# A change to a kernel

A Trainium2 kernel in raw Bass. Each change is traced through the code before it is run; then its result is given, and at the end why.

## The inputs

From the reference program:

~~~python
D_MODEL = 2048
BATCH = 1
SEQ = 256
DEPTH = 2
N_A_LAYERS = DEPTH // 2
N_B_LAYERS = DEPTH - N_A_LAYERS
S5_WIDTH = D_MODEL
S5_GROUP = 16
S5_GROUPS = S5_WIDTH // S5_GROUP
S5_STATE = 64
DT_MIN = 1e-3
DT_MAX = 1e-1
FOX_HEAD_DIM = 128
FOX_HEADS = D_MODEL // FOX_HEAD_DIM
FOX_WIDTH = FOX_HEADS * FOX_HEAD_DIM
Q_BLOCK = 128
RMS_EPS = 1e-6
NEG_INF = -1e30
F32 = jnp.float32
CHUNK = 64
EPS = 1e-6
NEG_INF_2 = -1e30
ROPE_BASE = 10000.0
RET_HEADS = 8
RET_DK = 128
RET_DV = 256
RET_QK_W = RET_HEADS * RET_DK
RET_V_W = RET_HEADS * RET_DV
MLA_HEADS = 16
MLA_Q_RANK = 512
MLA_KV_RANK = 512
MLA_NOPE = 128
MLA_ROPE = 64
MLA_DV = 128
MLA_V_W = MLA_HEADS * MLA_DV
N_BRANCH = 2
IN_SPLITS = (RET_QK_W, RET_QK_W, RET_V_W, RET_V_W, MLA_Q_RANK, MLA_KV_RANK, MLA_ROPE, MLA_V_W, N_BRANCH * D_MODEL)
D_IN = 2 * RET_QK_W + 2 * RET_V_W + MLA_Q_RANK + MLA_KV_RANK + MLA_ROPE + MLA_V_W + N_BRANCH * D_MODEL
_drawn_inputs = setup_inputs
def setup_inputs(seed=0):
    out = dict(first_inputs(seed))
    for name, value in second_inputs(seed + 1).items():
        if name != "x":
            out[name + "_2"] = value
    return out
def setup_inputs(seed=0):
    import zlib
    import numpy as np
    out = dict(_drawn_inputs(seed))
    spreads = {}
    factors = {'s5_a_re': 8.0,
     's5_b_glu': 8.0,
     'kv_norm': 3.648,
     'b_mod_2': 8.0,
     'g_norm_2': 8.0,
     'g_cq_2': 8.0,
     'g_ckv_2': 8.0,
     'w_uq_2': 5.787,
     'g_final_2': 2.82}
    for name, (base, spread) in spreads.items():
        noise = np.random.default_rng([zlib.crc32(name.encode()), seed]).standard_normal(out[name].shape)
        drawn = base * np.exp(spread * noise) if base else spread * noise
        out[name] = __import__('jax').numpy.asarray(drawn.astype(out[name].dtype))
    for name, factor in factors.items():
        out[name] = (out[name] * factor).astype(out[name].dtype)
    return out
~~~

## The kernel

This version passes the check below. Parts that the changes do not touch are left out, as marked.

~~~python
from contextlib import ExitStack
import math
import numpy as np
import concourse.bass as bass
from concourse import mybir
F32 = mybir.dt.float32
F32R = mybir.dt.float32r
I32 = mybir.dt.int32
ALU = mybir.AluOpType
ACT = mybir.ActivationFunctionType
AXX = mybir.AxisListType.X
P = 128
T = 256
D = 2048
KT = D // P
# ... lines 16 to 19 left out
TB = 64
NTB = T // TB
FOX_H, MLA_H, RET_H = 16, 16, 8
FOX_SCALE = 128 ** -0.5
MLA_SCALE = (128 + 64) ** -0.5
HG = 4
MLA_G = MLA_H // HG
BW = 2048
RAW, SPL = 4, 2
# ... lines 29 to 49 left out
JOBS, NBLOCKS = plan()
# ... lines 51 to 53 left out
VECS = ["norm_pre0", "norm_pre1", "norm_post0", "norm_post1", "kv_norm", "s5_d", "b_glu", "g_final",
# ... lines 55 to 87 left out
def hybrid_program(nc, x_t, wstream, modstream, vecs, s5_adt, s5_b, s5_c, fox_bf, positions,
                   eye, rope_inv, rope_swap, masks, decay, out):
    K = 1024
    BASE, TOP = 16512, 229344
    with ExitStack() as ctx:
        used = [BASE]
        def at(name, shape, dt, off):
            assert off + 4 * int(np.prod(shape[1:])) <= TOP, (name, off)
            return nc.alloc_sbuf_tensor_at(name, shape, dt, offset=off)
        def take(nbytes):
            o = used[0]
            used[0] += -(-nbytes // 32) * 32
            assert used[0] <= TOP, used[0]
            return o
# ... lines 102 to 109 left out
        whi = [at(f"whi{i}", [P, BW], F32R, o_hi + i * 8 * K) for i in range(SPL)]
        wlo = [at(f"wlo{i}", [P, BW], F32R, o_lo + i * 8 * K) for i in range(SPL)]
        modw = [at(f"modw{i}", [P, MODW], F32, o_mod + i * 4 * K) for i in range(2)]
        modacc = at("modacc", [P, MODW], F32, o_macc)
        w1, w2, w3 = (at(f"w{i + 1}", [P, KT, T], F32, o_w[i]) for i in range(3))
        stg = at("stg", [P, 2, 4, T], F32, o_stg)
        ident = at("ident", [P, P], F32, take(512))
        part = at("part", [P, P], F32, take(512))
# ... lines 118 to 124 stand in the diff
        gsc = at("gsc", [P, KT], F32, take(64))
        rstd = at("rstd", [P, T], F32, take(K))
        krope = at("krope", [P, T], F32, take(K))
        invf = at("invf", [P, 2], F32, take(32))
# ... lines 129 to 153 left out
        cqr = at("cqr", [P, 4, T], F32, o_cr)
        ckr = at("ckr", [P, 4, T], F32, o_cr + 4 * K)
        cqs = at("cqs", [P, 4, 2, T], F32R, o_h)
# ... lines 157 to 162 left out
        acc = [ctx.enter_context(nc.psum_tensor(f"acc{i}", [P, 512], F32)) for i in range(2)]
        bank = [ctx.enter_context(nc.psum_tensor(f"bank{i}", [P, 512], F32)) for i in range(6)]
# ... lines 165 to 167 left out
        def sem(name):
            if name not in sems:
                sems[name] = ctx.enter_context(nc.semaphore(name))
# ... lines 171 to 180 stand in the diff
            return ap2.rearrange("p (a m) -> p a m", a=1).to_broadcast([ap2.shape[0], n, ap2.shape[1]])
        def over(ap2, n):
            return ap2.rearrange("p (m a) -> p m a", a=1).to_broadcast([ap2.shape[0], ap2.shape[1], n])
        def tile(buf, i):
            if isinstance(i, int):
                return buf[:, i, :]
            return buf[:, bass.ds(i, 1), :].rearrange("p a t -> p (a t)")
# ... lines 188 to 193 left out
        def head_tile(g, t):
            if g % 2 == 0:
                return w1[:, t, :]
            return qkv_b[:, t, :] if t < 12 else w1[:, t + 2, :]
# ... lines 198 to 204 left out
        def blocks_of(eng, key, block, side=None, fresh=False):
            b0, _, nb, _ = JOBS[key]
# ... lines 207 to 223 left out
        def tiles_of(key, j, s):
            b0, t0, nb, per = JOBS[key]
            if per == 1:
                return [(j + t0, s + t0, j, 0)]
            before = sum(per[:s])
            return [(t0 + before + q, t0 + before + q, before + q, q) for q in range(per[s])]
# ... lines 230 to 238 left out
        def positive(j, n):
            return not isinstance(n, int) or n > 0
# ... lines 241 to 306 left out
        def _(act):
            link = linked(act, "act_step")
            def split_hi(n, s):
                slot = s % RAW
                act.wait_ge(raw_loaded[slot], n * 4 + (16 - 4 * slot))
                act.activation(whi[s % SPL][:, :], raw[slot][:, :], ACT.Copy).then_inc(w_hi_done, 1)
            def hi_piece(n, of, q):
                if q == 0:
                    act.wait_ge(raw_loaded[n % RAW], 16 * (n // RAW + 1))
# ... lines 316 to 332 stand in the diff
            def square_tile(name, buf, ready, n0):
                def side(j):
                    act.wait_ge(ready, n0 + j + 1)
                    if j >= 8:
                        act.wait_ge(sq_used, SQ_BEFORE[name] + j - 7)
                    act.activation(stg_tiles[:, j % 8, :], buf[:, j, :], ACT.Square).then_inc(sq_done, 1)
                return side
# ... lines 340 to 358 left out
            def attend_slot(a0, k, heads):
                if k + 1 < heads:
                    i, a = k + 1, a0 + k + 1
                    act.wait_ge(sem("att_max"), a + 1)
                    for n, (lo, hi) in enumerate(((0, 128), (128, 384))):
                        last = act.activation(smx[:, i % 2, lo:hi], smx[:, i % 2, lo:hi], ACT.Exp,
                                              bias=stat[:, i % 2, 2 + n:3 + n], accum_out=stat[:, i % 2, 4 + n:5 + n])
                    last.then_inc(sem("att_exp"), 1)
                if 0 <= k - 1 < heads:
                    i, a = k - 1, a0 + k - 1
                    act.wait_ge(sem("att_turned"), a + 1)
                    if a >= 2:
                        act.wait_ge(sem("att_out"), a - 1)
                    act.activation(ptx[:, i % 2, :], bank[2][:, 0:384], ACT.Copy)
                    act.activation(vtx[:, i % 2, :], bank[3][:, 0:256], ACT.Copy).then_inc(sem("att_copied"), 1)
# ... lines 374 to 387 left out
            for q in range(8):
                act.wait_ge(sem("b_turned"), q + 1)
                r, kt = divmod(q * 4, KT)
                act.activation(bt[r][:, kt:kt + 4, :], bank[q % 4][:, :].rearrange("p (a n) -> p a n", a=4), ACT.Copy
# ... lines 392 to 399 stand in the diff
                if b:
# ... lines 401 to 431 left out
            def glu_side(j):
                if j < 4:
                    if j >= 2:
                        act.wait_ge(sem("z_used"), j - 1)
# ... lines 436 to 445 stand in the diff
                    act.wait_ge(sq_used, SQ_BEFORE["mid"] + g - 1)
                act.wait_ge(sem("residual"), g + 1)
# ... lines 448 to 454 stand in the diff
                if j in (5, 7):
                    kind = (j - 5) // 2
# ... lines 457 to 464 stand in the diff
                    act.wait_ge(sem("forget_in"), 1)
                    link(act.activation(fcum[0:FOX_H, 1, :], fcum[0:FOX_H, 0, :], ACT.Abs))
                    act.activation(fcum[0:FOX_H, 1, :], fcum[0:FOX_H, 1, :], ACT.Exp, scale=-1.0).then_inc(sem("forget_exp"), 1)
# ... lines 468 to 474 stand in the diff
            attend_slot(0, -1, FOX_H)
            def z_gate(g):
                act.wait_ge(acc_summed, JOBS[(None, "foxz")][1] + 4 * g + 4)
                if g:
                    act.wait_ge(sem("silu_used"), g)
                act.activation(zsig[:, :, :], group(w1)(g), ACT.Sigmoid).then_inc(sem("silu_gate"), 1)
            def fox_side(j):
# ... lines 482 to 495 stand in the diff
                if l == 0:
# ... lines 497 to 503 left out
                    act.dma_start(dmat[:, :, :], decay).then_inc(sem("decay_loaded"), 16)
# ... lines 505 to 512 stand in the diff
                        act.wait_ge(sem("ret_turned"), r + 1)
                        if i >= 2:
# ... lines 515 to 521 stand in the diff
                        act.wait_ge(sem("gn_centred"), 4 * l + g + 1)
                        act.activation(stg_half(0), group(w2)(g), ACT.Square).then_inc(sem("gn_squared"), 1)
# ... lines 524 to 526 left out
                    if j % 4 == 2:
                        act.activation(group(w3)(g), group(w3)(g), ACT.Sigmoid).then_inc(sem("ga_gate"), 1)
                    if j == 15:
# ... lines 530 to 536 stand in the diff
                        act.wait_ge(sem("gn_normed"), 4 * l + 4)
# ... lines 538 to 544 stand in the diff
                        act.dma_start(away["gated_retention"], w2[:, :, :]).then_inc(sem("gated_away"), 16)
                    if j == 1:
                        squares(f"cq{l}", lambda g: cqr[:, :, :], lambda g: stg_half(0))
                    if j == 2:
# ... lines 549 to 556 stand in the diff
                    if j == 1:
                        root(f"ckv{l}")
                        split_x(f"ckv{l}", lambda g: ckr[:, :, :], cks, 0)
                    if j % 4 == 3:
                        g = j // 4
                        if g >= 2:
# ... lines 563 to 574 stand in the diff
                for g in range(4):
                    act.wait_ge(sem("att_stored"), a0 + 4 * g + 4)
                    act.activation(xs[:, 4 * g:4 * g + 4, 0, :], group(w2)(g), ACT.Copy).then_inc(x_hi_done, 1)
                def back_side(j):
                    if j < 4:
                        act.activation(group(w3)(j), group(w3)(j), ACT.Sigmoid).then_inc(sem("gb_gate"), 1)
                    if j == 0:
                        act.wait_ge(sem("gated_away"), 16 * (l + 1))
                        act.wait_ge(x_lo_done, SPLIT_BEFORE[f"mlagated{l}"] + 4)
# ... lines 584 to 600 stand in the diff
            link = linked(dve, "dve_step")
            def split_lo(n, s):
                dve.wait_ge(w_hi_done, n + 1)
                dve.tensor_tensor(out=wlo[s % SPL][:, :], in0=raw[s % RAW][:, :], in1=whi[s % SPL][:, :].bitcast(F32),
                                  op=ALU.subtract).then_inc(w_lo_done, 1)
            hi_pieces = [0]
            def lo_piece(n, of, q):
# ... lines 608 to 610 left out
                else:
                    dve.wait_ge(w_hi_done, n + 1)
                c = slice(q * BW // of, (q + 1) * BW // of)
                ins = dve.tensor_tensor(out=wlo[n % SPL][:, c], in0=raw[n % RAW][:, c], in1=whi[n % SPL][:, c].bitcast(F32),
# ... lines 615 to 621 stand in the diff
                    if mod:
                        dve.wait_ge(mod_reduced, 4 * mod)
                    dve.memset(modacc[:, :], 0.0).then_inc(mod_acc, 1)
                def one(j, s):
                    if mod is not None:
                        dve.wait_ge(mod_loaded[s % 2], j * 8 + (8 * (mod * MOD_STEPS - s % 2) + 16))
                        dve.wait_ge(mod_acc, j + (1 + (MOD_STEPS + 1) * mod))
                        dve.scalar_tensor_tensor(out=modacc[:, :], in0=modw[s % 2][:, :],
                                                 scalar=cact[:, bass.ds(j, 1)] if not isinstance(j, int) else cact[:, j:j + 1],
                                                 in1=modacc[:, :], op0=ALU.mult, op1=ALU.add).then_inc(mod_acc, 1)
                    piece, whole = pieces(key, j)
# ... lines 633 to 641 stand in the diff
                if mod is not None:
                    dve.wait_ge(mod_reduced, 4 * (mod + 1))
                    l, c = divmod(mod, MOD_CHUNKS)
                    b = VEC_AT[f"b_mod{l}"] + 8 * c
                    dve.tensor_tensor(out=modv[l][:, 8 * c:8 * c + 8], in0=bank[5][:, 0:8], in1=vec[:, b:b + 8],
                                      op=ALU.add).then_inc(mod_added, 1)
# ... lines 648 to 701 left out
            def rope(u, swapped, x, tmp, kind, n):
                dve.wait_ge(rope_swapped, u + 1)
                src = swapped.rearrange("p (a t) -> p a t", a=n)
                link(tt(tmp, src, bcast(trig[:, kind, 1, :], n), ALU.mult))
                link(tt(x, x, bcast(trig[:, kind, 0, :], n), ALU.mult))
                tt(x, x, tmp, ALU.add).then_inc(rope_done, 1)
            def attend_slot(a0, k, heads, scale, kind, finish):
                if k + 1 < heads:
                    i, a = k + 1, a0 + k + 1
                    dve.wait_ge(sem("att_scores"), a + 1)
                    if a >= 2:
                        dve.wait_ge(sem("att_turned"), a - 1)
                    link(dve.scalar_tensor_tensor(out=smx[:, i % 2, :], in0=bank[i % 2][:, 0:384], scalar=scale,
                                                  in1=mask[:, kind, :], op0=ALU.mult, op1=ALU.add))
                    dve.reduce_max(stat[:, i % 2, 0:1], smx[:, i % 2, 0:128], AXX)
                    link(dve.reduce_max(stat[:, i % 2, 1:2], smx[:, i % 2, 128:384], AXX))
                    dve.tensor_scalar(stat[:, i % 2, 2:4], stat[:, i % 2, 0:2], -1.0, None, ALU.mult).then_inc(sem("att_max"), 1)
                if 0 <= k < heads:
                    i, a = k, a0 + k
                    dve.wait_ge(sem("att_exp"), a + 1)
                    link(dve.reciprocal(stat[:, i % 2, 6:8], stat[:, i % 2, 4:6]))
                    dve.tensor_scalar(smx[:, i % 2, 0:128], smx[:, i % 2, 0:128], stat[:, i % 2, 6:7], None, ALU.mult)
                    dve.tensor_scalar(smx[:, i % 2, 128:384], smx[:, i % 2, 128:384], stat[:, i % 2, 7:8], None, ALU.mult
                                      ).then_inc(sem("att_probs"), 1)
                if 0 <= k - 2 < heads:
                    i, a = k - 2, a0 + k - 2
                    dve.wait_ge(sem("att_out"), a + 1)
                    finish(i, bank[4 + i % 2][:, 0:T]).then_inc(sem("att_stored"), 1)
# ... lines 730 to 774 left out
            tt(cact[:, :], cact[:, :], vec[:, VEC_AT["c"]:VEC_AT["c"] + KT], ALU.mult).then_inc(sem("cact_ready"), 1)
# ... lines 776 to 783 stand in the diff
                scanned = sem("s5_scanned")
# ... lines 785 to 823 left out
            def glu_side(j):
                if j < 4:
                    dve.wait_ge(sem("z_gate"), j + 1)
                    link(tt(stg_half(j), stg_half(j), group(w2)(j), ALU.mult))
                    tt(group(w1)(j), group(w1)(j), stg_half(j), ALU.mult).then_inc(sem("z_used"), 1)
                if j == 4:
# ... lines 830 to 848 stand in the diff
                    link(dve.tensor_copy(angs[0][:, :], posi[:, :]))
                if j in (4, 6):
                    kind = (j - 4) // 2
# ... lines 852 to 863 stand in the diff
                if j == 1:
# ... lines 865 to 867 left out
# ... lines 868 to 874 stand in the diff
                link(tt(gate, gate, z, ALU.mult))
                tt(x, x, gate, ALU.mult).then_inc(sem("silu_used"), 1)
            def fox_slot(k):
                attend_slot(0, k, FOX_H, 1.0, 0, lambda i, o: dve.tensor_copy(w3[:, i, :], o))
            def z_mul(g):
                dve.wait_ge(sem("att_stored"), 4 * g + 4)
                silu_mul(0, g, group(w1)(g), zsig[:, :, :], group(w3)(g))
            def fox_side(j):
                fox_slot(j)
# ... lines 884 to 897 stand in the diff
                silu0 = 4 + 8 * l
                mv = modv[l]
                link(dve.tensor_scalar(gsc[:, :], mv[:, KT:2 * KT], 1.0, None, ALU.add))
# ... lines 901 to 915 stand in the diff
                        r = RET_H * l + i
# ... lines 917 to 922 left out
                        tt(smx[:, i % 2, :], bank[i % 2][:, 0:384], dmat[:, i, :], ALU.mult).then_inc(sem("ret_decayed"), 1)
                        i -= 1
                    elif j < 15:
                        return
                    if i >= 0:
# ... lines 928 to 934 stand in the diff
# ... lines 935 to 940 left out
                    if j % 4 == 1:
                        dve.wait_ge(sem("gn_var"), n)
                        dve.tensor_scalar(vst, bank[1][:, :].rearrange("p (a t) -> p a t", a=2), EPS, None, ALU.add
                                          ).then_inc(sem("gn_eps"), 1)
                    if j % 4 == 2:
                        dve.wait_ge(sem("gn_root"), n)
# ... lines 947 to 961 stand in the diff
                    if j == 2:
                        rope(ROPE_L * l + 8, bank[4][:, 0:T], krope[:, :].rearrange("p (a t) -> p a t", a=1),
                             rstd[:, :].rearrange("p (a t) -> p a t", a=1), 1, 1)
                    if j % 4 == 3:
# ... lines 966 to 994 stand in the diff
                dve.wait_ge(acc_summed, JOBS[(l, "retproj")][1])
                def merge_side(j):
                    if j < 4:
                        dve.wait_ge(sem("gb_gate"), 4 * l + j + 1)
                        tt(group(w1)(j), group(w1)(j), group(w3)(j), ALU.mult).then_inc(sem("mla_weighed"), 1)
# ... lines 1000 to 1002 left out
                    if j >= 8:
                        t = 2 * (j - 8)
                        dve.wait_ge(acc_summed, JOBS[(l, "retproj")][1] + t + 2)
                        two = lambda b: b[:, t:t + 2, :]
                        link(tt(two(w3), two(w3), two(w2), ALU.mult))
                        ins = tt(two(w1), two(w1), two(w3), ALU.add)
                        if j % 2:
# ... lines 1010 to 1016 stand in the diff
                    split_x(f"merged{l}", group(w1), xs, g)
                dve.wait_ge(sem("residual_back"), 16 * (l + 1))
                def residual_side(j):
# ... lines 1020 to 1026 stand in the diff
                last = dve.scalar_tensor_tensor(out=w1[:, i, :], in0=h[:, i, :], scalar=vcol("g_final")(i), in1=rstd[:, :],
# ... lines 1028 to 1030 left out
        def _(pe):
            def project(key, x_split, fresh=None, cols=P, kts=KT, side=None, before_mod=None):
                b0 = JOBS[key][0]
                def one(j, s):
                    pe.wait_ge(w_lo_done, j + (b0 + 1))
                    w = (b0 + s) % SPL
                    for t, par, _, q in tiles_of(key, j, s):
                        if positive(j, t - 1):
                            pe.wait_ge(acc_summed, t - 1)
                        for k in range(kts):
# ... lines 1041 to 1050 stand in the diff
                    mod = MOD_JOBS.index(key)
                    pe.wait_ge(mod_acc, (MOD_STEPS + 1) * (mod + 1))
                    if before_mod:
                        pe.wait_ge(*before_mod)
                    for j in range(MODW // P):
                        for q in range(4):
                            rows = slice(32 * q, 32 * q + 32)
                            mm = pe.matmul(bank[5][rows, j:j + 1], modacc[:, j * P + 32 * q:j * P + 32 * q + 32], ones_1[:, :],
                                           start=True, stop=True)
                            if j == MODW // P - 1:
                                mm.then_inc(mod_reduced, 1)
            def sum_tile(name, j):
                pe.wait_ge(sq_done, SQ_BEFORE[name] + j + 1)
                pe.matmul(bank[0][:, 0:T], part[:, :], stg_tiles[:, j % 8, :], start=(j == 0), stop=(j == KT - 1),
                          skip_group_check=True).then_inc(sq_used, 1)
            def sum_side(name):
                return lambda j: sum_tile(name, j - 1) if j else None
            def rms(name, staging):
                n = NSQUARES[name]
                for g in range(n):
                    pe.wait_ge(sq_done, SQ_BEFORE[name] + g + 1)
                    for k in range(4):
                        mm = pe.matmul(bank[0][:, 0:T], part[:, :], staging(g)[:, k, :],
                                       start=(g == 0 and k == 0), stop=(g == n - 1 and k == 3))
                    mm.then_inc(sq_used, 1)
            def rope(swapped, x, kind):
                pe.matmul(swapped, swaps[:, kind, :], x, start=True, stop=True).then_inc(rope_swapped, 1)
            def attend_slot(a0, k, heads, scores, value):
                if k + 1 < heads:
                    i, a = k + 1, a0 + k + 1
                    if a >= 2:
                        pe.wait_ge(sem("att_max"), a - 1)
                    scores(i, bank[i % 2]).then_inc(sem("att_scores"), 1)
                if 0 <= k - 1 < heads:
                    i, a = k - 1, a0 + k - 1
                    if a:
                        pe.wait_ge(sem("att_copied"), a)
                    for m in range(2):
                        pe.transpose(bank[3][:, m * P:(m + 1) * P], value(i)[:, m * P:(m + 1) * P], ident[:, :])
                    pe.wait_ge(sem("att_probs"), a + 1)
                    for m in range(3):
                        mm = pe.transpose(bank[2][:, m * P:(m + 1) * P], smx[:, i % 2, m * P:(m + 1) * P], ident[:, :])
                    mm.then_inc(sem("att_turned"), 1)
                if 0 <= k - 2 < heads:
                    i, a = k - 2, a0 + k - 2
                    pe.wait_ge(sem("att_copied"), a + 1)
                    if a >= 2:
                        pe.wait_ge(sem("att_stored"), a - 1)
                    o = bank[4 + i % 2]
                    pe.matmul(o[:, 0:T], vtx[:, i % 2, 0:P], ptx[:, i % 2, 0:T], start=True, stop=False, skip_group_check=True)
                    pe.matmul(o[:, P:T], vtx[:, i % 2, P:T], ptx[:, i % 2, T:384], start=False, stop=True,
                              skip_group_check=True).then_inc(sem("att_out"), 1)
# ... lines 1103 to 1152 left out
            sum_tile("post0", KT - 1)
# ... lines 1154 to 1172 left out
            project((None, "foxz"), xs, side=fox_slot, before_mod=(sem("att_stored"), FOX_H - 2))
# ... lines 1174 to 1177 left out
            sum_tile("post1", KT - 1)
            for l in range(2):
# ... lines 1180 to 1231 left out
                project((l, "ga"), xs, side=ret_side, before_mod=(sem("ret_stored"), RET_H * (l + 1)))
# ... lines 1233 to 1258 left out
                a0 = FOX_H + MLA_H * l
                def mla_scores(i, b):
# ... lines 1261 to 1265 left out
                    for n, (lo, w) in enumerate(((0, P), (P, T))):
                        o = b[:, lo:lo + w]
                        pe.matmul(o, head_tile(g, m)[:, n * P:(n + 1) * P], head_tile(g, 6 + m)[:, 0:w], start=True, stop=False)
                        mm = pe.matmul(o, head_tile(g, 4 + m // 2)[half, n * P:(n + 1) * P], krope[half, 0:w], start=False, stop=True)
                    return mm
                mla_slot = lambda k: attend_slot(a0, k, MLA_H, mla_scores, lambda i: head_tile(i // HG, 10 + i % HG))
                for g in range(MLA_G):
                    project((l, f"uq{g}"), cqs, fresh=f"cq{l}" if g == 0 else None, kts=4)
                    def q_rope(j):
                        if j == 0:
                            pe.wait_ge(acc_summed, JOBS[(l, f"uq{g}")][1] + 6)
                            if g:
# ... lines 1278 to 1284 stand in the diff
                    mla_slot(k)
                project((l, "mlaproj"), xs, fresh=f"mlagated{l}", before_mod=(sem("att_stored"), a0 + MLA_H))
                project((l, "retproj"), xs, fresh=f"retgated{l}")
                nxt = "pre_l1" if l == 0 else "final"
# ... lines 1289 to 1344 left out
    cols = [col(parts[n]) for n in VECS] + [col(b_mod_2[0]), col(b_mod_2[1])]
# ... lines 1346 to 1363 left out
        rq, rk, rv, rg, cq, ckv, kr, mg, ga, gb = (w[:, cut[i]:cut[i + 1]] for i in range(10))
        stream += [blocks(m) for m in (rq, rk, rv, ga, rg, cq, ckv, np.concatenate([kr, kr], axis=1), mg)]
        uq = w_uq_2[l].reshape(512, MLA_H, 192)
        ukv = w_ukv_2[l].reshape(512, MLA_H, 256)
# ... lines 1368 to 1390 left out
~~~

## The check

Each version is built for the chip and then run in the instruction-level simulator with its race detector on. The run must end, and the outputs must be finite and agree with the reference within bounds. A version can fail by a data race, a semaphore race, a deadlock, NaN or inf, wrong values, a read of memory that it has not written, or a refusal by the build. The simulator fills memory that was never written with NaN and refuses most reads of bytes that still belong to an earlier tile.

## Change 1, to the kernel above

~~~diff
--- before.py
+++ after.py
@@ -118,7 +118,6 @@
         ones_1 = at("ones_1", [P, 1], F32, take(32))
         swaps = at("swaps", [P, 2, P], F32, take(1024))
         trig = at("trig", [P, 2, 2, T], F32, take(4 * K))
-        acctmp = at("acctmp", [P, 2, T], F32, take(2 * K))
         vec = at("vec", [P, NVEC], F32, take(4 * NVEC))
         modv = [at(f"modv{l}", [P, 48], F32, take(192)) for l in range(2)]
         cact = at("cact", [P, KT], F32, take(64))
@@ -171,10 +170,10 @@
             return sems[name]
         raw_loaded = [sem(f"raw_loaded{i}") for i in range(RAW)]
         mod_loaded = [sem(f"mod_loaded{i}") for i in range(2)]
-        (w_hi_done, w_lo_done, acc_done, acc_low_copied, acc_summed, mod_acc, mod_reduced, mod_added,
+        (w_hi_done, w_lo_done, acc_done, acc_summed, mod_acc, mod_reduced, mod_added,
          x_staged, x_hi_done, x_lo_done, sq_done, sq_used, ms_ready, ms_rooted, rstd_ready, params_loaded,
          s5_loaded, rope_swapped, rope_done) = map(sem, (
-             "w_hi_done", "w_lo_done", "acc_done", "acc_low_copied", "acc_summed", "mod_acc", "mod_reduced",
+             "w_hi_done", "w_lo_done", "acc_done", "acc_summed", "mod_acc", "mod_reduced",
              "mod_added", "x_staged", "x_hi_done", "x_lo_done", "sq_done", "sq_used", "ms_ready", "ms_rooted",
              "rstd_ready", "params_loaded", "s5_loaded", "rope_swapped", "rope_done"))
         def bcast(ap2, n):
@@ -316,17 +315,15 @@
                 c = slice(q * BW // of, (q + 1) * BW // of)
                 ins = act.activation(whi[n % SPL][:, c], raw[n % RAW][:, c], ACT.Copy)
                 ins.then_inc(w_hi_done if q == of - 1 else sem("w_hi_piece"), 1)
-            def project(key, side=None):
+            def project(key, dest, rows=P, side=None):
                 b0 = JOBS[key][0]
                 def one(j, s):
                     piece, whole = pieces(key, j)
-                    for t, par, _, q in tiles_of(key, j, s):
+                    for t, par, jt, q in tiles_of(key, j, s):
                         if piece:
                             hi_piece(*piece, q)
                         act.wait_ge(acc_done, t + 1)
-                        if positive(j, t - 1):
-                            act.wait_ge(acc_summed, t - 1)
-                        act.activation(acctmp[:, par % 2, :], acc[par % 2][:, T:2 * T], ACT.Copy).then_inc(acc_low_copied, 1)
+                        act.activation(dest(jt), acc[par % 2][0:rows, 0:T], ACT.Copy).then_inc(acc_summed, 1)
                     if whole and split_ahead(key, j):
                         split_hi(j + (b0 + SPL), b0 + s + SPL)
                 blocks_of(act, key, one, side)
@@ -392,8 +389,8 @@
                                ).then_inc(sem("bt_ready"), 1)
             act.wait_ge(sem("b_turned"), 8)
             split_x("pre0", stg_half, xs, 0)
-            project((None, "u"))
-            project((None, "z"))
+            project((None, "u"), lambda j: tile(w1, j))
+            project((None, "z"), lambda j: tile(w2, j))
             act.wait_ge(acc_done, 32)
             def gelu_act(b):
                 act.wait_ge(sem("s5_out"), 2 * (b + 1))
@@ -436,10 +433,10 @@
                     act.activation(stg_half(j), group(w2)(j), ACT.Sigmoid).then_inc(sem("z_gate"), 1)
                 elif j % 4 == 0:
                     glu_gate(j // 4 - 1)
-            project((None, "glu"), side=glu_side)
+            project((None, "glu"), lambda j: tile(w3, j), side=glu_side)
             glu_gate(3)
             split_x("s5gated", group(w1), xs, JOBS[(None, "s5out")][1])
-            project((None, "s5out"), side=square_tile("post0", w3, acc_summed, JOBS[(None, "s5out")][1]))
+            project((None, "s5out"), lambda j: tile(w3, j), side=square_tile("post0", w3, acc_summed, JOBS[(None, "s5out")][1]))
             root("post0")
             for g in range(4):
                 if g >= 2:
@@ -448,7 +445,7 @@
                 act.activation(stg_half(g), group(h)(g), ACT.Square).then_inc(sq_done, 1)
             root("mid")
             split_x("kv", stg_half, xs, JOBS[(None, "k")][1])
-            project((None, "k"))
+            project((None, "k"), lambda j: tile(w1, j))
             act.wait_ge(x_lo_done, SPLIT_BEFORE["kv"] + 4)
             act.dma_start(posi[:, :], positions).then_inc(sem("positions_loaded"), 16)
             def trig_side(j):
@@ -457,8 +454,8 @@
                     act.wait_ge(sem("trig_arg"), kind + 1)
                     act.activation(trig[:, kind, 0, :], trig[:, kind, 0, :], ACT.Sin)
                     act.activation(trig[:, kind, 1, :], trig[:, kind, 1, :], ACT.Sin).then_inc(sem("trig_ready"), 1)
-            project((None, "v"), side=trig_side)
-            project((None, "f"))
+            project((None, "v"), lambda j: tile(w2, j), side=trig_side)
+            project((None, "f"), lambda j: krope[0:FOX_H, :], rows=FOX_H)
             split_x("pre1", stg_half, xs, JOBS[(None, "q")][1])
             def forget(j):
                 if j == 0:
@@ -468,7 +465,7 @@
                 if j == 1:
                     act.wait_ge(sem("forget_1p"), 1)
                     act.activation(fcum[0:FOX_H, 1, :], fcum[0:FOX_H, 1, :], ACT.Ln).then_inc(sem("forget_ln"), 1)
-            project((None, "q"), side=forget)
+            project((None, "q"), lambda j: tile(w3, j), side=forget)
             act.wait_ge(acc_summed, JOBS[(None, "foxz")][1])
             for g in range(4):
                 act.activation(group(w3)(g), group(w3)(g), ACT.Copy, scale=FOX_SCALE).then_inc(sem("q_scaled"), 1)
@@ -482,14 +479,14 @@
                 attend_slot(0, j, FOX_H)
                 if j in (7, 11, 15):
                     z_gate(j // 4 - 1)
-            project((None, "foxz"), side=fox_side)
+            project((None, "foxz"), lambda j: tile(w1, j), side=fox_side)
             attend_slot(0, FOX_H, FOX_H)
             z_gate(3)
             act.wait_ge(acc_done, JOBS[(None, "foxout")][1])
             for g in range(4):
                 act.wait_ge(sem("silu_used"), g + 1)
                 act.activation(xs[:, 4 * g:4 * g + 4, 0, :], group(w3)(g), ACT.Copy).then_inc(x_hi_done, 1)
-            project((None, "foxout"), side=square_tile("post1", w1, acc_summed, JOBS[(None, "foxout")][1]))
+            project((None, "foxout"), lambda j: tile(w1, j), side=square_tile("post1", w1, acc_summed, JOBS[(None, "foxout")][1]))
             root("post1")
             for l in range(2):
                 silu0, gates0 = 4 + 8 * l, 8 * l
@@ -505,8 +502,9 @@
                 root(f"pre_l{l}")
                 split_x(f"pre_l{l}", stg_half, xs, JOBS[(l, "rq")][1])
                 act.dma_start(away["residual"], h[:, :, :]).then_inc(sem("residual_away"), 16)
-                for n in ("rq", "rk", "rv"):
-                    project((l, n))
+                project((l, "rq"), lambda j: tile(w1, j))
+                project((l, "rk"), lambda j: tile(w1, j + RET_H))
+                project((l, "rv"), lambda j: tile(w2, j))
                 def ret_side(j):
                     if j % 2 == 0:
                         i, r = j // 2, l * RET_H + j // 2
@@ -515,7 +513,7 @@
                             act.wait_ge(sem("ret_out"), r - 1)
                         act.activation(rvt[:, i % 2, :, :], bank[2 + i % 2][:, :].rearrange("p (a e) -> p a e", a=2), ACT.Copy
                                        ).then_inc(sem("ret_values"), 1)
-                project((l, "ga"), side=ret_side)
+                project((l, "ga"), lambda j: tile(w3, j), side=ret_side)
                 def norm_side(j):
                     g = j // 4
                     if j % 4 == 0:
@@ -530,7 +528,7 @@
                         act.wait_ge(sem("ga_gate"), 4 * l + 4)
                         act.dma_start(away["ga_gate"], w3[:, :, :]).then_inc(sem("ga_away"), 16)
                 act.wait_ge(acc_summed, JOBS[(l, "rg")][1])
-                project((l, "rg"), side=norm_side)
+                project((l, "rg"), lambda j: tile(w1, j), side=norm_side)
                 def silu_side(j):
                     if j == 0:
                         act.wait_ge(acc_summed, JOBS[(l, "cq")][1])
@@ -538,7 +536,7 @@
                     if j >= 2:
                         act.wait_ge(sem("silu_used"), silu0 + j - 1)
                     act.activation(stg_half(j), group(w1)(j), ACT.Sigmoid).then_inc(sem("silu_gate"), 1)
-                project((l, "cq"), side=silu_side)
+                project((l, "cq"), lambda j: tile(cqr, j), side=silu_side)
                 def cq_side(j):
                     if j == 0:
                         act.wait_ge(sem("silu_used"), silu0 + 4)
@@ -549,8 +547,8 @@
                         root(f"cq{l}")
                         act.wait_ge(sem("residual_away"), 16 * (l + 1))
                         split_x(f"cq{l}", lambda g: cqr[:, :, :], cqs, 0)
-                project((l, "ckv"), side=cq_side)
-                project((l, "kr"))
+                project((l, "ckv"), lambda j: tile(ckr, j), side=cq_side)
+                project((l, "kr"), lambda j: krope[:, :])
                 def mg_side(j):
                     if j == 0:
                         squares(f"ckv{l}", lambda g: ckr[:, :, :], lambda g: stg_half(0))
@@ -563,12 +561,15 @@
                             act.wait_ge(sem("silu_used"), silu0 + 4 + g - 1)
                         act.wait_ge(acc_summed, JOBS[(l, "mg")][1] + 4 * g + 4)
                         act.activation(stg_half(g), group(w2)(g), ACT.Sigmoid).then_inc(sem("silu_gate"), 1)
-                project((l, "mg"), side=mg_side)
+                act.wait_ge(sem("gated_away"), 16 * (l + 1))
+                project((l, "mg"), lambda j: tile(w2, j), side=mg_side)
                 a0 = FOX_H + MLA_H * l
                 for g in range(MLA_G):
-                    project((l, f"uq{g}"))
-                    project((l, f"ukv{g}"))
-                    project((l, f"gb{g}"), side=lambda j: attend_slot(a0, HG * g + j - 1, MLA_H))
+                    project((l, f"uq{g}"), lambda j: head_tile(g, j))
+                    project((l, f"ukv{g}"), lambda j: head_tile(g, 6 + j))
+                    if g == 0:
+                        act.wait_ge(sem("ga_away"), 16 * (l + 1))
+                    project((l, f"gb{g}"), lambda j: w3[:, HG * g + j, :], side=lambda j: attend_slot(a0, HG * g + j - 1, MLA_H))
                 attend_slot(a0, MLA_H - 1, MLA_H)
                 attend_slot(a0, MLA_H, MLA_H)
                 act.wait_ge(acc_done, JOBS[(l, "mlaproj")][1])
@@ -584,17 +585,17 @@
                         act.dma_start(w2[:, :, :], away["gated_retention"]).then_inc(sem("gated_back"), 16)
                     if j == 1:
                         act.dma_start(h[:, :, :], away["residual"]).then_inc(sem("residual_back"), 16)
-                project((l, "mlaproj"), side=back_side)
+                project((l, "mlaproj"), lambda j: tile(w1, j), side=back_side)
                 act.wait_ge(sem("gated_back"), 16 * (l + 1))
                 split_x(f"retgated{l}", group(w2), xs, JOBS[(l, "retproj")][1])
                 def ga_side(j):
                     if j == 4:
                         act.wait_ge(sem("mla_weighed"), 4 * (l + 1))
                         act.dma_start(w3[:, :, :], away["ga_gate"]).then_inc(sem("ga_back"), 16)
-                project((l, "retproj"), side=ga_side)
+                project((l, "retproj"), lambda j: tile(w2, j), side=ga_side)
                 split_x(f"merged{l}", group(w1), xs, JOBS[(l, "out")][1])
                 nxt = "pre_l1" if l == 0 else "final"
-                project((l, "out"), side=square_tile(nxt, h, sem("h_updated"), KT * l))
+                project((l, "out"), lambda j: tile(w2, j), side=square_tile(nxt, h, sem("h_updated"), KT * l))
             root("final")
         @block.vector
         def _(dve):
@@ -615,7 +616,7 @@
                                         op=ALU.subtract)
                 if q == of - 1:
                     ins.then_inc(w_lo_done, 1)
-            def project(key, dest, rows=P, side=None):
+            def project(key, side=None):
                 b0 = JOBS[key][0]
                 mod = MOD_JOBS.index(key) if key in MOD_JOBS else None
                 if mod is not None:
@@ -633,9 +634,6 @@
                     for t, par, jt, q in tiles_of(key, j, s):
                         if piece:
                             lo_piece(*piece, q)
-                        dve.wait_ge(acc_low_copied, t + 1)
-                        dve.tensor_tensor(out=dest(jt), in0=acc[par % 2][0:rows, 0:T], in1=acctmp[0:rows, par % 2, :],
-                                          op=ALU.add).then_inc(acc_summed, 1)
                     if whole and split_ahead(key, j):
                         split_lo(j + (b0 + SPL), b0 + s + SPL)
                 blocks_of(dve, key, one, side)
@@ -776,8 +774,9 @@
             split_lo(0, 0)
             split_lo(1, 1)
             norm_split("pre0", h, vcol("norm_pre0"))
-            project((None, "u"), lambda j: tile(w1, j))
-            project((None, "z"), lambda j: tile(w2, j))
+            project((None, "u"))
+            project((None, "z"))
+            dve.wait_ge(acc_summed, 32)
             link(dve.memset(state[1][:, :, :, TB - 1], 0.0))
             def scan(b, t0=0, t1=TB):
                 dve.wait_ge(sem("bu_copied"), 16 * (b + 1))
@@ -830,19 +829,19 @@
                     dve.wait_ge(sem("z_used"), 4)
                 if j in (5, 9, 13):
                     glu_mul(j // 4 - 1)
-            project((None, "glu"), lambda j: tile(w3, j), side=glu_side)
+            project((None, "glu"), side=glu_side)
             glu_mul(3)
             for g in range(4):
                 dve.wait_ge(x_staged, STAGED_BEFORE["s5gated"] + g + 1)
                 split_x("s5gated", group(w1), xs, g)
-            project((None, "s5out"), lambda j: tile(w3, j))
+            project((None, "s5out"))
             rms("post0")
             add_normed(w3, vcol("norm_post0"), 0)
             rms("mid")
             norm_split("kv", h, vcol("kv_norm"))
             link(dve.memset(fcum[:, :, :], 0.0))
             link(dve.memset(fcum[0:FOX_H, 3, :], 1.0))
-            project((None, "k"), lambda j: tile(w1, j))
+            project((None, "k"))
             def trig_side(j):
                 if j == 3:
                     dve.wait_ge(sem("positions_loaded"), 16)
@@ -852,12 +851,13 @@
                     link(dve.tensor_scalar(angs[1][:, :], angs[0][:, :], invf[:, kind:kind + 1], None, ALU.mult))
                     link(reduce_angle(trig[:, kind, 1, :], angs[1][:, :], angs[2][:, :], False))
                     reduce_angle(trig[:, kind, 0, :], angs[1][:, :], angs[2][:, :], True).then_inc(sem("trig_arg"), 1)
-            project((None, "v"), lambda j: tile(w2, j), side=trig_side)
+            project((None, "v"), side=trig_side)
             norm_split("pre1", h, vcol("norm_pre1"), stage_only=True)
-            project((None, "f"), lambda j: krope[0:FOX_H, :], rows=FOX_H)
+            project((None, "f"))
             F = [fcum[0:FOX_H, i, :] for i in range(5)]
             def forget(j):
                 if j == 0:
+                    dve.wait_ge(acc_summed, JOBS[(None, "q")][1])
                     dve.tensor_scalar(F[0], krope[0:FOX_H, :], bfv[:, :], None, ALU.add).then_inc(sem("forget_in"), 1)
                     dve.wait_ge(sem("forget_exp"), 1)
                     dve.tensor_scalar(F[1], F[1], 1.0, None, ALU.add).then_inc(sem("forget_1p"), 1)
@@ -868,7 +868,7 @@
                     link(dve.tensor_tensor_scan(out=F[2], data0=F[3], data1=F[0], initial=0.0, op0=ALU.mult, op1=ALU.add))
                     dve.tensor_scalar(F[4], F[2], -1.0, None, ALU.mult).then_inc(sem("cum_ready"), 1)
             norm_split("pre1", h, vcol("norm_pre1"), first=2)
-            project((None, "q"), lambda j: tile(w3, j), side=forget)
+            project((None, "q"), side=forget)
             dve.wait_ge(sem("masks_loaded"), 16)
             def silu_mul(base, g, z, gate, x):
                 dve.wait_ge(sem("silu_gate"), base + g + 1)
@@ -884,14 +884,14 @@
                 if j in (7, 11, 15):
                     z_mul(j // 4 - 1)
             fox_slot(-1)
-            project((None, "foxz"), lambda j: tile(w1, j), side=fox_side)
+            project((None, "foxz"), side=fox_side)
             fox_slot(FOX_H)
             fox_slot(FOX_H + 1)
             z_mul(3)
             for g in range(4):
                 dve.wait_ge(sem("silu_used"), g + 1)
                 split_x("foxgated", group(w3), xs, g)
-            project((None, "foxout"), lambda j: tile(w1, j))
+            project((None, "foxout"))
             rms("post1")
             add_normed(w1, vcol("norm_post1"), 1)
             for l in range(2):
@@ -901,15 +901,15 @@
                 link(tt(gsc[:, :], gsc[:, :], vec[:, VEC_AT[f"g_norm{l}"]:VEC_AT[f"g_norm{l}"] + KT], ALU.mult))
                 rms(f"pre_l{l}")
                 norm_split(f"pre_l{l}", h, lambda i: gsc[:, i:i + 1], shift=lambda i: mv[:, i:i + 1])
-                project((l, "rq"), lambda j: tile(w1, j))
-                project((l, "rk"), lambda j: tile(w1, j + RET_H))
+                project((l, "rq"))
+                project((l, "rk"))
                 def rope_side(j):
                     if j == 1:
                         dve.wait_ge(sem("trig_ready"), 2)
                     if j % 2:
                         u = j // 2
                         rope(ROPE_L * l + u, bank[u % 4][:, :], w1[:, 2 * u:2 * u + 2, :], stg[:, u % 2, 0:2, :], 0, 2)
-                project((l, "rv"), lambda j: tile(w2, j), side=rope_side)
+                project((l, "rv"), side=rope_side)
                 def ret_side(j):
                     i = j // 2
                     if j % 2 == 0:
@@ -928,7 +928,7 @@
                         dve.wait_ge(sem("ret_out"), RET_H * l + i + 1)
                         dve.tensor_copy(w2[:, 2 * i:2 * i + 2, :], bank[4 + i % 2][:, :].rearrange("p (a t) -> p a t", a=2)
                                         ).then_inc(sem("ret_stored"), 1)
-                project((l, "ga"), lambda j: tile(w3, j), side=ret_side)
+                project((l, "ga"), side=ret_side)
                 pair = lambda ap: ap.rearrange("p (a b) t -> p a b t", a=2)
                 vst = stg[:, 1, 0:2, :]
                 def norm_side(j):
@@ -947,15 +947,15 @@
                         link(dve.reciprocal(vst, vst))
                         vb = vst.rearrange("p a (b t) -> p a b t", b=1).to_broadcast([P, 2, 2, T])
                         tt(pair(group(w2)(g)), pair(group(w2)(g)), vb, ALU.mult).then_inc(sem("gn_normed"), 1)
-                project((l, "rg"), lambda j: tile(w1, j), side=norm_side)
+                project((l, "rg"), side=norm_side)
                 dve.wait_ge(sem("gn_normed"), 4 * l + 4)
-                project((l, "cq"), lambda j: tile(cqr, j),
+                project((l, "cq"),
                         side=lambda j: silu_mul(silu0, j, group(w1)(j), stg_half(j), group(w2)(j)))
                 def latent(n, lat, dst):
                     rms(f"{n}{l}")
                     norm_split(f"{n}{l}", lat, vcol(f"g_{n}{l}"), staged=lambda g: lat[:, :, :], dst=dst)
-                project((l, "ckv"), lambda j: tile(ckr, j), side=lambda j: latent("cq", cqr, cqs) if j == 2 else None)
-                project((l, "kr"), lambda j: krope[:, :])
+                project((l, "ckv"), side=lambda j: latent("cq", cqr, cqs) if j == 2 else None)
+                project((l, "kr"))
                 def mg_side(j):
                     if j == 1:
                         latent("ckv", ckr, cks)
@@ -966,29 +966,26 @@
                         g = j // 4
                         dve.wait_ge(sem("silu_gate"), silu0 + 4 + g + 1)
                         tt(group(w2)(g), group(w2)(g), stg_half(g), ALU.mult).then_inc(sem("silu_used"), 1)
-                dve.wait_ge(sem("gated_away"), 16 * (l + 1))
-                project((l, "mg"), lambda j: tile(w2, j), side=mg_side)
+                project((l, "mg"), side=mg_side)
                 dve.wait_ge(sem("silu_used"), silu0 + 8)
                 a0 = FOX_H + MLA_H * l
                 def mla_slot(k):
                     attend_slot(a0, k, MLA_H, MLA_SCALE, 1, lambda i, o: tt(w2[:, i, :], w2[:, i, :], o, ALU.mult))
                 for g in range(MLA_G):
-                    project((l, f"uq{g}"), lambda j: head_tile(g, j))
+                    project((l, f"uq{g}"))
                     def q_rope(j):
                         u = ROPE_L * l + 9 + 2 * g + j
                         dve.wait_ge(rope_done, u)
-                        rope(u, bank[5][:, j * T:(j + 1) * T], head_tile(g, 4 + j).rearrange("p (a t) -> p a t", a=1),
+                        rope(u, bank[5 - j][:, 0:T], head_tile(g, 4 + j).rearrange("p (a t) -> p a t", a=1),
                              rstd[:, :].rearrange("p (a t) -> p a t", a=1), 1, 1)
-                    project((l, f"ukv{g}"), lambda j: head_tile(g, 6 + j), side=q_rope)
-                    if g == 0:
-                        dve.wait_ge(sem("ga_away"), 16 * (l + 1))
-                    project((l, f"gb{g}"), lambda j: w3[:, HG * g + j, :], side=lambda j: mla_slot(HG * g + j - 1))
+                    project((l, f"ukv{g}"), side=q_rope)
+                    project((l, f"gb{g}"), side=lambda j: mla_slot(HG * g + j - 1))
                 for k in range(MLA_H - 1, MLA_H + 2):
                     mla_slot(k)
                 dve.wait_ge(sem("att_stored"), a0 + MLA_H)
                 for g in range(4):
                     split_x(f"mlagated{l}", group(w2), xs, g)
-                project((l, "mlaproj"), lambda j: tile(w1, j))
+                project((l, "mlaproj"))
                 dve.wait_ge(sem("gated_back"), 16 * (l + 1))
                 for g in range(4):
                     split_x(f"retgated{l}", group(w2), xs, g)
@@ -1010,7 +1007,7 @@
                             ins.then_inc(x_staged, 1)
                         else:
                             ins.then_inc(sem("merged_half"), 1)
-                project((l, "retproj"), lambda j: tile(w2, j), side=merge_side)
+                project((l, "retproj"), side=merge_side)
                 for g in range(4):
                     dve.wait_ge(sem("merged_half"), 4 * l + g + 1)
                     dve.wait_ge(x_staged, STAGED_BEFORE[f"merged{l}"] + g + 1)
@@ -1020,7 +1017,7 @@
                     dve.wait_ge(acc_summed, JOBS[(l, "out")][1] + j + 1)
                     dve.scalar_tensor_tensor(out=h[:, j, :], in0=w2[:, j, :], scalar=mv[:, 2 * KT + j:2 * KT + j + 1],
                                              in1=h[:, j, :], op0=ALU.mult, op1=ALU.add).then_inc(sem("h_updated"), 1)
-                project((l, "out"), lambda j: tile(w2, j), side=residual_side)
+                project((l, "out"), side=residual_side)
                 dve.wait_ge(sem("h_updated"), KT * (l + 1))
             rms("final")
             for i in range(KT):
@@ -1041,10 +1038,10 @@
                             if fresh and isinstance(j, int) and j == 0 and q == 0 and k % 4 == 0:
                                 pe.wait_ge(x_lo_done, SPLIT_BEFORE[fresh] + k // 4 + 1)
                             c = (q * kts + k) * cols
-                            pe.matmul(acc[par % 2][0:cols, :], whi[w][:, c:c + cols], x_split[:, k, :, :],
-                                      start=(k == 0), stop=False, skip_group_check=True)
-                            mm = pe.matmul(acc[par % 2][0:cols, 0:T], wlo[w][:, c:c + cols], x_split[:, k, 0, :],
-                                           start=False, stop=(k == kts - 1), skip_group_check=True)
+                            a = acc[par % 2][0:cols, 0:T]
+                            pe.matmul(a, whi[w][:, c:c + cols], x_split[:, k, 0, :], start=(k == 0), stop=False)
+                            pe.matmul(a, whi[w][:, c:c + cols], x_split[:, k, 1, :], start=False, stop=False)
+                            mm = pe.matmul(a, wlo[w][:, c:c + cols], x_split[:, k, 0, :], start=False, stop=(k == kts - 1))
                         mm.then_inc(acc_done, 1)
                 blocks_of(pe, key, one, side, fresh)
                 if key in MOD_JOBS:
@@ -1278,7 +1275,9 @@
                                 pe.wait_ge(sem("att_stored"), a0 + HG * g - 4)
                             else:
                                 pe.wait_ge(mod_added, 10)
-                        rope(bank[5][:, j * T:(j + 1) * T], head_tile(g, 4 + j), 1)
+                        elif g:
+                            pe.wait_ge(sem("att_stored"), a0 + HG * g - 3)
+                        rope(bank[5 - j][:, 0:T], head_tile(g, 4 + j), 1)
                     project((l, f"ukv{g}"), cks, fresh=f"ckv{l}" if g == 0 else None, kts=4, side=q_rope)
                     project((l, f"gb{g}"), xs, side=lambda j: mla_slot(HG * g + j - 1))
                 for k in range(MLA_H - 1, MLA_H + 2):
~~~

### Trace

1. The diff, hunk by hunk.
- 118, 171: `acctmp` and semaphore `acc_low_copied` are removed.
- 316: ScalarE `project` now copies `acc[par % 2][0:rows, 0:T]` to `dest(jt)` and increments `acc_summed`; its wait on `acc_summed, t - 1` goes.
- 392 to 584: ScalarE calls receive the destinations (`w1`, `w2`, `w3`, `krope`, `cqr`, `ckr`, `head_tile`); waits on `gated_away` and `ga_away` move to ScalarE.
- 615, 633: VectorE `project` loses its add and its `acc_low_copied` wait.
- 776 to 1020: VectorE calls lose `dest`; waits added are `acc_summed, 32` and, in `forget`, `acc_summed, JOBS[(None, "q")][1]`; `q_rope` reads `bank[5 - j][:, 0:T]`.
- 1041: three matmuls per k into `acc[par % 2][0:cols, 0:T]`.
- 1278: rope writes `bank[5 - j]`; j = 1, g > 0 waits `att_stored, a0 + HG * g - 3`.

2. Arithmetic. Before: columns 0:T held hi·xhi + lo·xhi, columns T:2T held hi·xlo, added later. Now all three products accumulate in 256 columns, `start` only on the first at k = 0. The Trainium skill, "PSUM — Partial Sum Buffer", states that the first matmul clears the written bits and later ones add. The sum is the same. For `f`, `rows=FOX_H` copies 16 partitions to `krope[0:16]`. A ScalarE fp32 read of PSUM with SBUF output is legal.

3. Accumulator handshake. Tile t = 0 and 1: TensorE does not wait; ScalarE waits `acc_done, 1` and `2`. Tile 2 reuses `acc[0]` after `acc_summed, 1`, the copy of tile 0. Tile 31 waits for 30, the copy of tile 29 in `acc[1]`. One increment per tile remains, so all counts hold. The removed ScalarE wait guarded `acctmp`; it also made ScalarE observe its predecessor's increments, but copy t follows `acc_done, t + 1`, which follows `acc_summed, t - 1` on TensorE. This closes.

4. What the move removes. The destination writes stood in VectorE's stream, behind every earlier VectorE access to those buffers. Now ScalarE writes them. Each destination needs a chain from earlier VectorE readers to the ScalarE copy, and each VectorE reader needs a chain from that copy, such as a wait on `acc_summed`. One chain survives: TensorE's `w_lo_done, j + (b0 + 1)` waits on VectorE's split of that block, in most jobs a `split_lo` issued while VectorE handles the block `SPL` = 2 earlier. So VectorE may be about two blocks behind the copy. A `fresh` job also waits `x_lo_done`.

5. Readers with printed waits. `scan` follows `acc_summed, 32`, both `u` and `z`. `forget` waits for the first tile number of `q`, which counts the `f` tile. `residual_side` waits `+ j + 1`, `merge_side` waits `t + 2`. The ropes wait `rope_swapped`, and TensorE waits `acc_summed, ...uq{g}[1] + 6`. `merge_side` at j < 4 reads `w1` after `acc_summed, JOBS[(l, "retproj")][1]`. All are closed by those lines. `glu_mul`, `add_normed` and `rms` are left out.

6. `mg` into `w2`, `gb0` into `w3`. The outgoing DMAs read them; `act.wait_ge(sem("gated_away"), 16 * (l + 1))` and the `ga_away` wait now stand before the ScalarE copies. In `mla_slot`, VectorE's `w2` product follows `silu_used, silu0 + 8`. Both moves are complete.

7. `foxz` into `w1`. If the keys in `w1` are the score operand, tile j overwrites head j's keys. Those reads are TensorE's, and `acc_done` of tile j comes after TensorE's side slots; the scores function is left out. `z_gate` waits `acc_summed` for 4g + 4 tiles before reading, and `z_mul` follows `silu_gate`.

8. `foxout` into `w1`, `s5out` into `w3`, `mlaproj` into `w1`. ScalarE waits `silu_used, g + 1` for g = 0..3 before `foxout`, which covers `z_mul`'s reads of `w1`. The splits feed `x_lo_done`. Closed through the split.

9. `retproj` into `w2`. VectorE's `split_x(f"retgated{l}", group(w2), ...)` reads `w2`; `fresh=f"retgated{l}"` makes tile 0 wait `x_lo_done` for all four groups (k = 0, 4, 8, 12). `out` into `w2` follows ScalarE's `split_x("merged")`, behind `x_staged`. Ordered.

10. `rg` into `w1`, `cq`, `ckv`, `kr`. `w1` held rotated q and k, read by TensorE in `ga`; ScalarE waits `acc_summed, JOBS[(l, "rg")][1]`, and for l = 0 TensorE passes `ret_stored` at the end of `ga`. `krope` for l = 0 was last read in `forget`, many blocks earlier.

11. New rope banks, g = 1, l = 0: a0 = 16. j = 0 writes `bank[5]` after `att_stored, 16`; j = 1 writes `bank[4]` after `att_stored, 17`. Slots run in `gb0` are k = -1, 0, 1, 2; only k = 2 has k - 2 >= 0, head 0, output in `bank[4]`, stored count 17. So 17 is reachable and covers `bank[4]`. For g = 3: last slot k = 10, head 8, `bank[4]`, count a0 + 9 = a0 + 12 - 3; head 7 in `bank[5]` gives a0 + 8. The counts fit.

12. Does the next attention output collide with VectorE's rope read? In `gb1`, k = 3 writes head 1 into `bank[5]`, waiting `att_copied` and `att_stored, a - 1`; k = 4 writes head 2 into `bank[4]`. The same slot k = 3 first computes scores of head 4, which need the rotated q; that wait lies in lines 1261 to 1265, left out. For `bank[4]`, head 2's output needs `att_copied`; the part of its chain through `att_turned` from `att_probs` of head 2, issued by VectorE in `gb0`, before the rope, is by itself too early. `w_lo_done` may not close it: `ukv` has two side calls, j = 0, 1, so VectorE issues the split of `gb1` block 1 at the end of `ukv` block 1 or later, and of block 2 after the rope. Whether the side runs before or after the block is in `blocks_of`, left out. Head 4's scores at k = 3 and head 5's at k = 4 use `head_tile(g, 4 + m // 2)`, m = 0, 1, only rope j = 0. Slot k = 4 also waits `att_probs, a + 1` for head 3, issued by VectorE in slot k = 3, after both ropes, and this wait precedes head 2's output matmul. That line orders `bank[4]`.

13. g = 0, j = 1: no new wait before writing `bank[4]`. Its last reader is VectorE's `krope` rope in `mg_side` at j = 2. TensorE has since passed `w_lo_done` for `mg` blocks beyond 5, issued after that rope, whose read is `link`ed. Separate banks remove the former write and read of one bank.

14. `uq{g}`, `ukv{g}` into `head_tile`. `uq2` overwrites `w1[0:6]`, group 0's q; all scores of head 3 ran at k = 2. `ukv2` overwrites values 10..13; head 3's value transposes run at k = 4 in `gb1`, earlier on TensorE. For odd g, `w1[14]`, `w1[15]` hold values of heads 6, 7, read at k = 7, 8 in `gb2`, before `ukv3`. VectorE's rope writes precede the scores that use them.

15. `glu` into `w3` and `q` into `w3`, `k`, `v`: earlier users are mostly in left-out lines; `k` follows the `kv` split after `add_normed`.

16. Weighing. No printed line yields a fault; space shrinks by 2 KiB. The riskiest new accesses are the ScalarE destination copies, closed by the moved DMA waits and `acc_summed` waits, and `bank[4]` in `q_rope`, closed by `att_stored, a0 + HG * g - 3` and `att_probs`. The remaining risk is a race against a left-out VectorE reader. The version is expected to pass.

Verdict before the run: it passes the check (chance of passing: 62 in 100).

### Result

The version passed the check. It also gave the right result on a Trainium2 chip.

## Why change 1 passed

A near version failed with a data race:

~~~text
PsumBankConflict: PSUM bank conflict (core 0): PE WRITE(bank5) and the earlier DVE READ(bank5) both use PSUM bank 7, partitions 0-31, and nothing orders them: the earlier instruction is DVE instruction #1945 and engine PE is only synchronized with DVE instructions through #1944.
Prior Instruction I-7884 : DVE TensorTensor wait:S[rope_swapped]>=10 out=[dt.float32@rstd_76_set:[[256, 128], [1, 256]]] in=[dt.float32@bank5_set:[[512, 128], [1, 256]], dt.float32@trig_70_set+768:[[1024, 128], [1, 256]]] op=AluOpType.mult  update:S[dve_step]++1
[cut]
~~~

From that version to this one:

~~~diff
--- before.py
+++ after.py
@@ -977,5 +977,5 @@
                         u = ROPE_L * l + 9 + 2 * g + j
                         dve.wait_ge(rope_done, u)
-                        rope(u, bank[5][:, j * T:(j + 1) * T], head_tile(g, 4 + j).rearrange("p (a t) -> p a t", a=1),
+                        rope(u, bank[5 - j][:, 0:T], head_tile(g, 4 + j).rearrange("p (a t) -> p a t", a=1),
                              rstd[:, :].rearrange("p (a t) -> p a t", a=1), 1, 1)
                     project((l, f"ukv{g}"), side=q_rope)
@@ -1276,5 +1276,7 @@
                             else:
                                 pe.wait_ge(mod_added, 10)
-                        rope(bank[5][:, j * T:(j + 1) * T], head_tile(g, 4 + j), 1)
+                        elif g:
+                            pe.wait_ge(sem("att_stored"), a0 + HG * g - 3)
+                        rope(bank[5 - j][:, 0:T], head_tile(g, 4 + j), 1)
                     project((l, f"ukv{g}"), cks, fresh=f"ckv{l}" if g == 0 else None, kts=4, side=q_rope)
                     project((l, f"gb{g}"), xs, side=lambda j: mla_slot(HG * g + j - 1))
~~~

The weakest place was `q_rope`. In the near version both rotations used halves of `bank[5]`. The message's prior instruction I-7884 waits `rope_swapped>=10`, so u = 9: l = 0, g = 0, j = 0, VectorE's first multiply reading columns 0:256. The TensorE write is likely the j = 1 matmul into the other half, which had no wait of its own. The rule is in the message and in the Trainium skill, "PSUM — Partial Sum Buffer": two engines on one bank and quadrant collide even on disjoint columns.

The same shared-bank lines stand in the original passing kernel. There `pe.wait_ge(acc_summed, t - 1)` counted VectorE's adds, which likely ordered TensorE behind that read; `blocks_of` is left out. ScalarE now increments `acc_summed`, and TensorE was synchronized only through #1944, one short of #1945.

`bank[5 - j][:, 0:T]` on both engines sends j = 1 to `bank[4]`, so the pair no longer shares a bank. `bank[4]` also takes even heads' attention output, and `pe.wait_ge(sem("att_stored"), a0 + HG * g - 3)` covers its last reader: count 17 at l = 0, g = 1 (head 0), a0 + 9 at g = 3 (head 8). The bank split without that wait: not run.

The trace in hindsight. Steps 11 to 13 decided it: the counts 17 and a0 + 9 recount correctly, and step 13's "Separate banks remove the former write and read of one bank" names what the near version hit. That got one line and was not tied to step 4's lost VectorE ordering, its likely origin. Steps 5, 7, 8, 12, 13 and 15 rested partly on left-out lines (`blocks_of`, `glu_mul`, `add_normed`, `rms`, the score waits, the `fresh` arguments of `foxout` and `s5out`). The race detector's pass settles, for the check, step 16's doubt about a left-out VectorE reader and step 12's unprinted ordering of `bank[5]`.

To carry over. When a semaphore's increment moves from one engine to another, list what its waiters were also ordered behind on the old engine, and recheck each PSUM bank that TensorE writes while that engine reads it, halves of one bank included. When a write moves to another bank, count the wait that covers that bank's last reader.
